# A change to a kernel

A Trainium2 kernel in raw Bass. Each change is traced through the code before it is run; then its result is given, and at the end why.

## The inputs

From the reference program:

~~~python
D_MODEL = 1024
BATCH = 1
SEQ = 1024
DEPTH = 2
CONV_CH = 512
CONV_W = 3
MLA_HEADS = 8
QK_NOPE = 64
QK_ROPE = 32
V_DIM = 64
Q_RANK = 384
KV_RANK = 256
ROPE_THETA = 10000.0
ATTN_BLOCK = 128
EVEN_SPLITS = (CONV_CH, 2 * CONV_CH, 3 * CONV_CH, 3 * CONV_CH + Q_RANK, 3 * CONV_CH + Q_RANK + KV_RANK)
EVEN_IN = 3 * CONV_CH + Q_RANK + KV_RANK + QK_ROPE
EVEN_MIX = CONV_CH + MLA_HEADS * V_DIM
SG_WIDTH = 1024
SG_GROUPS = 8
SG_CHUNK = 128
N_GROUPS = 4
EXP_PER_GROUP = 8
N_EXPERTS = N_GROUPS * EXP_PER_GROUP
TOP_K = 2
D_EXPERT = 512
MOE_BLOCK = 128
PLE_DIM = 256
N_EVEN = (DEPTH + 1) // 2
N_ODD = DEPTH // 2
NORM_EPS = 1e-6
NEG_INF = -1e30
kernel_name = "hybrid_conv_mla_sgmlp_hmoe"
~~~

The reference program's inputs, by name, type and shape:

~~~text
x: float32 [1, 1024, 1024]
p: float32 [2, 1, 1024, 256]
positions: int32 [1, 1024]
norm_mix: float32 [2, 1024]
norm_ffn: float32 [2, 1024]
w_in_e: float32 [1, 1024, 2208]
conv_w: float32 [1, 3, 512]
q_norm: float32 [1, 384]
w_q_up: float32 [1, 384, 768]
kv_norm: float32 [1, 256]
w_kv_up: float32 [1, 256, 1024]
w_out_e: float32 [1, 1024, 1024]
w_in_o: float32 [1, 1024, 2048]
v_norm: float32 [1, 1024]
w_s: float32 [1, 8, 128, 128]
b_s: float32 [1, 8, 128]
w_out_o: float32 [1, 1024, 1024]
w_router_group: float32 [2, 1024, 4]
w_router_expert: float32 [2, 1024, 32]
w_gate: float32 [2, 32, 1024, 512]
w_up: float32 [2, 32, 1024, 512]
w_down: float32 [2, 32, 512, 1024]
norm_ple: float32 [2, 1024]
w_ple_gate: float32 [2, 1024, 1024]
w_ple_proj: float32 [2, 256, 1024]
final_norm: float32 [1024]
~~~

## The kernel

This version passes the check below. Parts that the changes do not touch are left out, as marked.

~~~python
from contextlib import ExitStack
import numpy as np
import concourse.bass as bass
from concourse import mybir
F32 = mybir.dt.float32
F32R = mybir.dt.float32r
I32 = mybir.dt.int32
BF16 = mybir.dt.bfloat16
ALU = mybir.AluOpType
ACT = mybir.ActivationFunctionType
AXX = mybir.AxisListType.X
P = 128
D = 1024
T = 1024
NT = T // P
KD = D // P
# ... lines 17 to 21 left out
H, NOPE, ROPE, VD = 8, 64, 32, 64
DQK = NOPE + ROPE
# ... lines 24 to 26 left out
UNIT = 2048
RING = 6
SPLIT = 4
# ... lines 30 to 38 left out
class Tally:
    def __init__(self, sem):
        self.sem, self.base, self.k = sem, 0, 0
    def inc(self, ins, n=1):
# ... lines 43 to 55 left out
class Count:
    def __init__(self, sem, base):
        self.sem, self.base = sem, base
    def __call__(self, n):
        return self.sem, n + self.base
def program(nc, A, out):
    with ExitStack() as ctx:
# ... lines 63 to 68 left out
        def count(name, total):
            c, at = counts.get(name) or (sem(name), 0)
            counts[name] = c, at + total
            return Count(c, at)
# ... lines 73 to 81 stand in the diff
        causal = keep("causal", [P, P])
        ones_b = keep("ones_b", [P, P], BF16)
# ... lines 84 to 86 left out
        ss = keep("ss", [P, NT])
        rstd = keep("rstd", [P, NT])
# ... lines 89 to 93 left out
        gain = keep("gain", [P, D])
        fence = keep("fence", [P, 10])
        ARENA = top[0]
# ... lines 97 to 102 stand in the diff
                assert self.at <= SBUF_END, (name, self.at - SBUF_END)
                return t
        banks = ctx.enter_context(nc.psum_tensor("banks", [P, 8 * 512], F32))
        def bank(b, n=1):
            return banks[:, b * 512:(b + n) * 512]
# ... lines 108 to 115 left out
        ring_full = [sem(f"ring_full{i}") for i in range(RING)]
        unit_pe = sem("unit_pe")
        unit_dve = sem("unit_dve")
        class Stream:
            def __init__(self):
                self.owner = []
                self.n_pe = self.n_dve = 0
            def dense(self, n):
                first = len(self.owner)
                for _ in range(n):
                    self.n_pe += 1
                    self.owner.append((unit_pe, self.n_pe))
                return first
            def expert(self, n):
                first = len(self.owner)
# ... lines 131 to 134 left out
            def wait_free(self, sp, u):
                if u >= RING:
                    sp.wait_ge(*self.owner[u - RING])
        stream = Stream()
        def full(eng, u):
            eng.wait_ge(ring_full[u % RING], 16 * (u // RING + 1))
        def load_unit(sp, u, src, n, parts=P):
            stream.wait_free(sp, u)
# ... lines 143 to 149 stand in the diff
                self.s_g = count("norm_gain", 16)
                self.s_ss = count("norm_squares", NT)
                self.s_mean = count("norm_mean", 2)
# ... lines 153 to 163 stand in the diff
                sp.dma_start(gain[:], self.gain_row.partition_broadcast(P)).then_inc(self.s_g.sem, 16)
            def sp_store(self, sp):
                for t in range(NT):
                    sp.wait_ge(*self.s_xn(t + 1))
                    sp.dma_start(self.store[t * P:(t + 1) * P, :], self.xn[:, t % self.nbuf, :])\
                      .then_inc(self.s_st[t % self.nbuf].sem, 16)
            def act(self, act, last=None):
                def square(t):
# ... lines 172 to 188 stand in the diff
                    if t >= 1:
                        square(t - 1)
# ... lines 191 to 200 stand in the diff
                    dve.tensor_scalar(rstd[:, 4 * n:4 * n + 4], ss[:, 4 * n:4 * n + 4], 1.0 / D, EPS,
                                      ALU.mult, ALU.add).then_inc(self.s_mean.sem, 1)
# ... lines 203 to 221 stand in the diff
                mean(0)
                last(5)
                invert(0)
                dve.wait_ge(*self.s_g(16))
                scale(0)
                last(6)
                scale(1)
                last(7)
                scale(2)
                mean(1)
# ... lines 232 to 283 stand in the diff
                  .then_inc(s_x[n], 16)
            sp.dma_start(cols[:], A["cols"]).then_inc(s_load, 16)
        def setup_pool(pool):
            pool.memset(ident[:], 0.0).then_inc(pool_chain.sem, 1)
# ... lines 288 to 304 left out
        yt0 = a0("yt", [P, KD, T])
# ... lines 306 to 313 left out
        pt = xt0[:, 4:6, :]
# ... lines 315 to 319 left out
        REG = slice(64, 96)
# ... lines 321 to 331 left out
        s_wh = [sem("s_wh0"), sem("s_wh1")]
# ... lines 333 to 346 left out
        s_yte = sem("s_yte")
        def in_sp(sp):
            sp.dma_start(posi[REG, :], A["positions"].partition_broadcast(32)).then_inc(s_pos, 16)
            for n, (u, w) in enumerate(zip(in_units, IN_W)):
                src = A["w_in_kv"] if n == 1 else A["w_in_e"][4 if n == 0 else n - 2]
# ... lines 352 to 376 left out
        WQ = 3 * DQK
        def head_product(pe, dst, m, hf, b):
            rank, nk, first, step, w = ((cq, 3, 0, DQK, DQK), (ckv, 2, WQ, NOPE, NOPE))[m]
# ... lines 380 to 421 left out
        def in_act(act):
            for g, group in enumerate(GROUPS):
# ... lines 424 to 427 left out
                src = bank(g % 8)
                if group[0] == "in":
# ... lines 430 to 433 left out
                    elif n == 1:
                        dst, src = (ckv[:, b, sl], src) if b < 2 else (rt[REG, 0, sl], src[REG, :])
# ... lines 436 to 586 left out
        def att_pe(pe):
            ahead(pe, s_ptr, s_pv)
            def scores(i, n, last=False):
# ... lines 590 to 597 left out
                for c in range(0, (b + 1) * P, 512):
                    w = min(512, (b + 1) * P - c)
                    dst = bank(2 * (n % 2), 2)[:, c:c + w]
                    last = c + w == (b + 1) * P
# ... lines 602 to 642 left out
        def pt_out(eng, write, parity, s_done, i, n):
            for nn, j0, cnt, g in PT_GROUPS:
                if nn == n and g % 2 == parity:
                    eng.wait_ge(s_ptr, GT * i + (g + 2))
                    eng.wait_ge(s_pv, STEPS * i + (max(n - 1, 0) + 1))
                    write(pt[:, n % 2, j0 * P:(j0 + cnt) * P], bank(4 + g % 2)[:, 0:cnt * P]).then_inc(s_done, 1)
        def att_act(act):
            ahead(act, s_qkv, s_exp, s_pta)
            def exps(i, n):
# ... lines 652 to 656 left out
                act.activation(prob[:, n % 2, 0:w], bank(2 * (n % 2), 2)[:, 0:w], ACT.Exp,
                               bias=lrow[:, 2 * NT + b:2 * NT + b + 1],
                               accum_out=lrow[:, u * NT + b:u * NT + b + 1]).then_inc(s_exp, 1)
            def turn(i, last):
                for n in range(STEPS):
                    u, b = n // NT, n % NT
# ... lines 663 to 668 stand in the diff
            exps(0, 0)
            turns(act, turn)
        def att_dve(dve):
# ... lines 672 to 685 left out
            def turn(i, last):
                for n in range(STEPS):
                    u, b = n // NT, n % NT
# ... lines 689 to 694 stand in the diff
                        rope_step(dve, 1 - u, b - 3)
# ... lines 696 to 704 left out
        def yt_pe(pe):
            pe.wait_ge(s_o, 1 + H * NT)
            for t in range(NT):
                if t >= 2:
                    pe.wait_ge(s_yte, t - 1)
# ... lines 710 to 712 left out
        def yt_act(act):
            for t in range(NT):
                act.wait_ge(s_yt, t + 1)
# ... lines 716 to 738 stand in the diff
                tag = self.tag = f"m{l}_"
                a = Arena(tag)
                self.hi = a("hi", [P, SPLIT, UNIT], F32R)
                self.lo = a("lo", [P, SPLIT, UNIT], F32R)
# ... lines 743 to 748 left out
                self.y = a("y", [P, 2, D])
                self.xf = a("xf", [P, D])
                self.hf = a("hf", [P, F])
# ... lines 752 to 757 stand in the diff
                self.oh = b("oh", [P, 2, NT, E])
# ... lines 759 to 768 left out
                self.iot = b("iot", [P, T // P - 1])
                self.part = b("part", [P, 1])
                self.base = b("base", [P, 2, NT])
                self.q_s = b("q_s", [P, 2 * NT, P], BF16)
# ... lines 773 to 781 stand in the diff
                def S(n, total):
                    return count("moe_" + n, total)
# ... lines 784 to 795 left out
                self.s_of, self.s_ow, self.s_oi, self.s_ox, self.s_op, self.s_oa, self.s_od, self.s_oy = (
                    Count(sem(f"beyond{l}_{n}"), 0)
# ... lines 798 to 802 left out
            def tile(self, t):
                return self.s_comb(2 * t + 2)
# ... lines 805 to 857 left out
            def route_dve(self, dve):
# ... lines 859 to 887 left out
                for k in range(2):
                    m, first, oh = sm[:, 2 + k, :], sm[:, 8 + k, :], self.oh[:, k]
# ... lines 890 to 985 left out
            def full(self, eng, e, r, what, half):
                u, ur = self.unit(e, what, half), self.unit(r, what, half)
                g0, gr = self.first, self.first + self.unit(r, what, half)
                turns = gr // RING + 1
                if isinstance(e, int):
                    eng.wait_ge(ring_full[gr % RING], 16 * turns)
                else:
                    eng.wait_ge(ring_full[gr % RING], (e - r) * 16 + 16 * turns)
# ... lines 994 to 999 left out
            def sp(self, sp):
                self.over_loop(sp, lambda e, r: [self.load(sp, x, rx, w, hf)
                                                 for (x, w), (rx, _) in zip(self.steps(e), self.steps(r))
                                                 for hf in range(2)])
# ... lines 1004 to 1091 left out
                def x_hi(e, r):
                    act.wait_ge(*self.s_xtr(e + 1))
                    if not isinstance(e, int) or e >= 2:
                        act.wait_ge(*self.s_use(self.used(e - 2, "u")))
                    act.activation(self.xh[:, r % 2, :], bank(0, 2), ACT.Copy).then_inc(self.s_xh.sem, 1)
# ... lines 1097 to 1130 left out
            def dve(self, dve):
                def x_lo(e, r):
                    dve.wait_ge(*self.s_xh(e + 1))
                    dve.tensor_tensor(self.xl[:, r % 2, :], bank(0, 2), self.xh[:, r % 2, :].bitcast(F32),
                                      ALU.subtract).then_inc(self.s_xl.sem, 1)
# ... lines 1136 to 1170 left out
            def pool(self, pool):
                def gather(e):
                    self.gather(pool, idx_x[:, e:e + 1], self.xg[:, e % 2, :]).then_inc(self.s_gx[e % 2].sem, 16)
                def store(e):
# ... lines 1175 to 1195 left out
            def beyond_sp(self, sp):
                sp.wait_ge(unit_dve, stream.owner[self.first + 6 * E - 1][1])
                n = self.number(sp)
                with sp.If(n > 0):
                    with sp.Fori(0, n) as j:
                        sp.wait_ge(*self.s_of(j + 1))
                        e = sp.value_load(ov_e[0:1, bass.ds(j, 1)], min_val=0, max_val=E - 1)
                        for m, (w, q) in enumerate((("w_gate", KD), ("w_up", KD), ("w_down", F // P))):
                            src = A[w][self.l].rearrange("e (p q) n -> e p (q n)", q=q)[bass.ds(e, 1)]
# ... lines 1205 to 1275 left out
            def combine_pool(self, pool, rows):
                both = y_dram.rearrange("(k t p) d -> t p k d", k=2, p=P)
                for t in range(NT):
                    if t >= ROWS:
                        pool.wait_ge(*self.s_comb(2 * (t - ROWS + 1)))
                    pool.dma_start(rows[:, t % ROWS, :, :], both[t]).then_inc(self.s_row[t % ROWS].sem, 16)
            def combine_dve(self, dve, rows, t):
                dve.wait_ge(*self.s_row[t % ROWS](16 * (t // ROWS + 1)))
                for k in range(2):
                    if k:
                        dve.wait_ge(*self.s_comb(2 * t + 1))
                    dve.scalar_tensor_tensor(h[:, t, :], rows[:, t % ROWS, k, :],
                                             w_tok[:, k * NT + t:k * NT + t + 1], h[:, t, :],
                                             ALU.mult, ALU.add).then_inc(self.s_comb.sem, 1)
        class Ple:
# ... lines 1291 to 1320 stand in the diff
                for g in range(2 * NT):
                    t, c = divmod(g, 2)
                    if g < 2:
                        full(pe, self.proj_units + c)
# ... lines 1325 to 1331 stand in the diff
                pe.wait_ge(*self.s_pr(2 * NT))
                pe.nop().then_inc(unit_pe, 2)
            def act_proj(self, act, t):
# ... lines 1335 to 1375 stand in the diff
                self.xt = a("xt", [P, KD, T])
                self.ut = a("ut", [P, KD, T])
                self.v = a("v", [P, NT, SG])
                self.ws = a("ws", [P, SGG, P])
                self.bs = a("bs", [P, SGG, P])
                self.tmp = a("tmp", [P, 2, 512])
                self.norm = NormTranspose(A["norm_mix"][1:2, :], self.xt, self.v[:, 0:4, :], ready)
                self.units = [stream.dense(2) for _ in range(4)]
                self.s_ws, self.s_bs, self.s_mask, self.s_u, self.s_ue, self.s_v, self.s_ve, self.s_sq, self.s_r, self.s_vs, self.s_s, self.s_t, self.s_y = (
                    Count(sem("gmlp_" + n), 0) for n in ("ws", "bs", "mask", "u", "ue", "v", "ve", "sq", "r", "vs", "s", "t", "y"))
            def sp(self, sp):
                for c, u in enumerate(self.units):
# ... lines 1388 to 1394 stand in the diff
            def pool(self, pool):
                pool.wait_ge(*self.s_ws(16))
                pool.affine_select(out=self.ws[:], in_=self.ws[:], compare_op=ALU.is_ge, fill=0.0, base=0,
                                   pattern=[[0, SGG], [1, P]], channel_multiplier=-1).then_inc(self.s_mask.sem, 1)
            def pe(self, pe):
# ... lines 1400 to 1437 left out
                for g in range(SGG):
                    for hf in range(2):
# ... lines 1440 to 1446 left out
                        ins.then_inc(self.s_s.sem, 1)
            def act(self, act):
                for g in range(16):
                    b, hf = divmod(g, 2)
                    act.wait_ge(*self.s_u(g + 1))
                    act.activation(self.ut[:, b, hf * 512:(hf + 1) * 512], bank(4 + g % 4),
                                   ACT.Gelu_apprx_tanh).then_inc(self.s_ue.sem, 1)
                for n in range(16):
                    c, t = divmod(n, NT)
                    act.wait_ge(*self.s_v(n + 1))
                    act.activation(self.v[:, t, c * 512:(c + 1) * 512], bank(n % 4),
                                   ACT.Gelu_apprx_tanh).then_inc(self.s_ve.sem, 1)
                act.wait_ge(*self.s_ve(16))
                for t in range(NT):
                    act.activation(self.xt[:, t, :], self.v[:, t, :], ACT.Square,
# ... lines 1462 to 1467 stand in the diff
                dve.wait_ge(*self.s_r(2))
                dve_chain.link(dve, dve.reciprocal(rstd[:], rstd[:]))
# ... lines 1470 to 1474 left out
                for n in range(16):
# ... lines 1476 to 1478 left out
                    dve.wait_ge(*self.s_s(n + 1))
                    dve.scalar_tensor_tensor(tmp.rearrange("p (t c) -> p t c", c=P),
                                             bank(4 + n % 4).rearrange("p (t c) -> p t c", c=P),
                                             cols[:, C_VN + g:C_VN + g + 1],
                                             self.bs[:, g, :].unsqueeze(1).to_broadcast([P, 4, P]),
# ... lines 1484 to 1489 stand in the diff
                self.s_g, self.s_ss, self.s_mean, self.s_root, self.s_o, self.s_out = (
                    Count(sem("final_" + n), 0) for n in ("gain", "squares", "mean", "root", "o", "out"))
            def sp(self, sp):
                sp.wait_ge(*self.prior.s_xn(NT))
                sp.dma_start(gain[:], A["final_norm"].partition_broadcast(P)).then_inc(self.s_g.sem, 16)
                for t in range(NT):
                    sp.wait_ge(*self.s_o(t + 1))
                    sp.dma_start(out[t * P:(t + 1) * P, :], h[:, t, :]).then_inc(self.s_out.sem, 16)
                sp.wait_ge(*self.s_out(16 * NT))
            def act(self, act, last):
                def square(t):
# ... lines 1501 to 1507 stand in the diff
                    act.activation(rstd[:, 4 * n:4 * n + 4], rstd[:, 4 * n:4 * n + 4], ACT.Sqrt)\
                       .then_inc(self.s_root.sem, 1)
# ... lines 1510 to 1517 left out
            def dve(self, dve, last):
                def mean(n):
                    dve.wait_ge(*self.s_ss(4 * n + 4))
                    dve.tensor_scalar(rstd[:, 4 * n:4 * n + 4], ss[:, 4 * n:4 * n + 4], 1.0 / D, EPS,
                                      ALU.mult, ALU.add).then_inc(self.s_mean.sem, 1)
                def scale(n):
                    dve.wait_ge(*self.s_root(n // 4 + 1))
                    if n % 4 == 0:
                        dve_chain.link(dve, dve.reciprocal(rstd[:, n:n + 4], rstd[:, n:n + 4]))
                    dve.scalar_tensor_tensor(h[:, n, :], h[:, n, :], rstd[:, n:n + 1], gain[:],
                                             ALU.mult, ALU.mult).then_inc(self.s_o.sem, 1)
# ... lines 1529 to 1532 left out
                dve.wait_ge(*self.s_g(16))
# ... lines 1534 to 1540 left out
                for t in range(4, NT):
                    scale(t)
# ... lines 1543 to 1549 stand in the diff
        block = ctx.enter_context(nc.Block())
        @block.sync
        def _(sp):
            setup_sp(sp)
# ... lines 1554 to 1560 stand in the diff
                moe.norm.sp_store(sp)
                ple.norm.sp(sp)
                moe.sp(sp)
                moe.beyond_sp(sp)
                ple.sp(sp)
# ... lines 1566 to 1574 stand in the diff
            setup_pool(pool)
            for moe, ple in ((moe0, ple0), (moe1, ple1)):
                moe.iotas(pool)
# ... lines 1578 to 1583 left out
        def _(act):
            norm0.act(act)
            in_act(act)
# ... lines 1587 to 1626 stand in the diff
                pe.wait_ge(s, v)
# ... lines 1628 to 1633 left out
            for moe, ple in ((moe0, ple0), (moe1, ple1)):
                moe.norm.pe(pe)
                moe.route_pe(pe)
# ... lines 1637 to 1643 stand in the diff
                    gate1.pe(pe)
                    out1.pe(pe)
def _panels(w, width):
# ... lines 1647 to 1653 left out
    half = ROPE // 2
# ... lines 1655 to 1691 left out
~~~

## The check

Each version is built for the chip and then run in the instruction-level simulator with its race detector on. The run must end, and the outputs must be finite and agree with the reference within bounds. A version can fail by a data race, a semaphore race, a deadlock, NaN or inf, wrong values, a read of memory that it has not written, or a refusal by the build. The simulator fills memory that was never written with NaN and refuses most reads of bytes that still belong to an earlier tile.

## Change 1, to the kernel above

~~~diff
--- before.py
+++ after.py
@@ -73,9 +73,10 @@
         top = [(nc.sbuf_base + 63) // 64 * 64]
         def keep(name, shape, dt=F32):
             t = nc.alloc_sbuf_tensor_at(name, shape, dt, offset=top[0])
-            top[0] += (int(np.prod(shape[1:])) * 4 + 31) // 32 * 32
+            top[0] += (int(np.prod(shape[1:])) * (2 if dt is BF16 else 4) + 31) // 32 * 32
             return t
         h = keep("h", [P, NT, D])
+        ring_lo = nc.alloc_sbuf_tensor_at("ring_lo", [P, RING, UNIT], F32R, offset=top[0])
         ring = keep("ring", [P, RING, UNIT])
         ident = keep("ident", [P, P])
         ones = keep("ones", [P, P])
@@ -97,6 +98,9 @@
         class Arena:
             def __init__(self, tag):
                 self.tag, self.at = tag, ARENA
+            def go(self, kib):
+                self.at = ARENA + kib * 1024
+                return self
             def __call__(self, name, shape, dt=F32):
                 t = nc.alloc_sbuf_tensor_at(f"{self.tag}_{name}", shape, dt, offset=self.at)
                 self.at += (int(np.prod(shape[1:])) * 4 + 31) // 32 * 32
@@ -143,7 +147,8 @@
             sp.dma_start(ring[:, u % RING, 0:n], src).then_inc(ring_full[u % RING], 16)
         class NormTranspose:
             prior = None
-            def __init__(self, gain_row, xt, xn, ready, store=None):
+            def __init__(self, gain_row, xt, xn, ready, store=None, product=None):
+                self.product = product
                 self.gain_row, self.xt, self.xn, self.ready, self.store = gain_row, xt, xn, ready, store
                 self.prior, NormTranspose.prior = NormTranspose.prior, self
                 self.nbuf = xn.shape[1]
@@ -153,11 +158,11 @@
                 self.s_root = count("norm_root", 2)
                 self.s_xn = count("norm_xn", NT)
                 self.s_tr = count("norm_tr", 2 * NT)
-                self.s_evA = count("norm_evA", NT)
-                self.s_evD = count("norm_evD", NT)
+                if not product:
+                    self.s_evA, self.s_evD = count("norm_evA", NT), count("norm_evD", NT)
+                    self.done = [self.s_evA(NT), self.s_evD(NT)]
                 self.s_st = [count(f"norm_store{i}", 16 * NT // self.nbuf) for i in range(self.nbuf)] \
                     if store is not None else None
-                self.done = [self.s_evA(NT), self.s_evD(NT)]
             def sp(self, sp):
                 if self.prior:
                     sp.wait_ge(*self.prior.s_xn(NT))
@@ -172,17 +177,12 @@
                     act.wait_ge(*self.ready(t))
                     if t:
                         act.wait_ge(*self.s_ss(t))
-                    act.activation(bank(2, 2), h[:, t, :], ACT.Square, accum_out=ss[:, t:t + 1])\
+                    act.activation(bank(6, 2), h[:, t, :], ACT.Square, accum_out=ss[:, t:t + 1])\
                        .then_inc(self.s_ss.sem, 1)
                 def root(n):
                     act.wait_ge(*self.s_mean(n + 1))
                     act.activation(rstd[:, 4 * n:4 * n + 4], rstd[:, 4 * n:4 * n + 4], ACT.Sqrt)\
                        .then_inc(self.s_root.sem, 1)
-                def out(t):
-                    act.wait_ge(*self.s_tr(2 * t + 1))
-                    act.activation(self.xt[:, 0:4, t * P:(t + 1) * P],
-                                   bank(2 * (t % 2)).rearrange("p (k c) -> p k c", c=P),
-                                   ACT.Copy).then_inc(self.s_evA.sem, 1)
                 for t in range(NT):
                     if last:
                         last(t)
@@ -191,10 +191,35 @@
                     if t == 5:
                         root(0)
                 square(NT - 1)
-                out(0)
+                self.out_act(act, 0)
                 root(1)
-                for t in range(1, NT):
-                    out(t)
+                for t in range(1, 2 if self.product else NT):
+                    self.out_act(act, t)
+            def out_act(self, act, t):
+                if self.product:
+                    act.wait_ge(*self.s_tr(2 * t + 2))
+                    self.product.x_hi(act, t, bank(2 * (t % 2), 2))
+                else:
+                    act.wait_ge(*self.s_tr(2 * t + 1))
+                    act.activation(self.xt[:, 0:4, t * P:(t + 1) * P],
+                                   bank(2 * (t % 2)).rearrange("p (k c) -> p k c", c=P),
+                                   ACT.Copy).then_inc(self.s_evA.sem, 1)
+            def out_dve(self, dve, t):
+                if self.product:
+                    self.product.x_lo(dve, t, bank(2 * (t % 2), 2))
+                else:
+                    dve.wait_ge(*self.s_tr(2 * t + 2))
+                    dve.tensor_copy(self.xt[:, 4:8, t * P:(t + 1) * P],
+                                    bank(2 * (t % 2) + 1).rearrange("p (k c) -> p k c", c=P))\
+                       .then_inc(self.s_evD.sem, 1)
+            def scale(self, dve, t):
+                b = t % self.nbuf
+                if t >= self.nbuf:
+                    dve.wait_ge(*self.s_tr(2 * (t - self.nbuf + 1)))
+                    if self.s_st:
+                        dve.wait_ge(*self.s_st[b](16 * (t // self.nbuf)))
+                dve.scalar_tensor_tensor(self.xn[:, b, :], h[:, t, :], rstd[:, t:t + 1], gain[:],
+                                         ALU.mult, ALU.mult).then_inc(self.s_xn.sem, 1)
             def dve(self, dve, last=None):
                 def mean(n):
                     dve.wait_ge(*self.s_ss(4 * n + 4))
@@ -203,19 +228,7 @@
                 def invert(n):
                     dve.wait_ge(*self.s_root(n + 1))
                     dve_chain.link(dve, dve.reciprocal(rstd[:, 4 * n:4 * n + 4], rstd[:, 4 * n:4 * n + 4]))
-                def scale(t):
-                    b = t % self.nbuf
-                    if t >= self.nbuf:
-                        dve.wait_ge(*self.s_tr(2 * (t - self.nbuf + 1)))
-                        if self.s_st:
-                            dve.wait_ge(*self.s_st[b](16 * (t // self.nbuf)))
-                    dve.scalar_tensor_tensor(self.xn[:, b, :], h[:, t, :], rstd[:, t:t + 1], gain[:],
-                                             ALU.mult, ALU.mult).then_inc(self.s_xn.sem, 1)
-                def out(t):
-                    dve.wait_ge(*self.s_tr(2 * t + 2))
-                    dve.tensor_copy(self.xt[:, 4:8, t * P:(t + 1) * P],
-                                    bank(2 * (t % 2) + 1).rearrange("p (k c) -> p k c", c=P))\
-                       .then_inc(self.s_evD.sem, 1)
+                scale, out = (lambda t: self.scale(dve, t)), (lambda t: self.out_dve(dve, t))
                 last = last or (lambda t: None)
                 for t in range(5):
                     last(t)
@@ -232,52 +245,78 @@
                 out(0)
                 scale(3)
                 invert(1)
-                for t in range(1, NT):
+                for t in range(1, 2 if self.product else NT):
                     out(t)
                     if t + 3 < NT:
                         scale(t + 3)
+            def tile_dve(self, dve, t):
+                if t + 2 < NT:
+                    self.out_dve(dve, t + 2)
+                if t + 5 < NT:
+                    self.scale(dve, t + 5)
+            def transposes(self, pe, t):
+                pe.wait_ge(*self.s_xn(t + 1))
+                for half in range(2):
+                    if t >= 2:
+                        pe.wait_ge(*(self.product.s_xl if self.product else (self.s_evA, self.s_evD)[half])(t - 1))
+                    for k in range(4):
+                        ins = pe.transpose(bank(2 * (t % 2) + half)[:, k * P:(k + 1) * P],
+                                           self.xn[:, t % self.nbuf, (4 * half + k) * P:(4 * half + k + 1) * P],
+                                           ident[:])
+                    ins.then_inc(self.s_tr.sem, 1)
             def pe(self, pe):
                 for t in range(NT):
-                    pe.wait_ge(*self.s_xn(t + 1))
-                    if t == 1:
-                        pe.wait_ge(*self.s_ss(NT))
-                    for half in range(2):
-                        if t >= 2:
-                            pe.wait_ge(*(self.s_evA, self.s_evD)[half](t - 1))
-                        for k in range(4):
-                            ins = pe.transpose(bank(2 * (t % 2) + half)[:, k * P:(k + 1) * P],
-                                               self.xn[:, t % self.nbuf, (4 * half + k) * P:(4 * half + k + 1) * P],
-                                               ident[:])
-                        ins.then_inc(self.s_tr.sem, 1)
-        class TokenMajor:
-            def __init__(self, tag, xt, panels, kd, width, first_bank=4, nbanks=4):
-                self.xt, self.panels, self.kd, self.width = xt, panels, kd, width
-                self.units = [stream.dense(2) for _ in panels]
-                self.b0, self.nb = first_bank, nbanks
-                self.n = len(panels) * NT
-                self.s_mm = count("out_mm", self.n)
-                self.s_take = count("out_take", self.n)
+                    self.transposes(pe, t)
+        class TileProduct:
+            def __init__(self, panels, hi, xh, xl, taken):
+                self.panels, self.hi, self.xh, self.xl, self.taken = panels, hi, xh, xl, taken
+                self.first = stream.dense(4)
+                self.s_wh, self.s_wl = count("dense_w_hi", 4), count("dense_w_lo", 4)
+                self.s_xh, self.s_xl = count("dense_x_hi", NT), count("dense_x_lo", NT)
+                self.s_mm = count("dense_mm", 2 * NT)
             def sp(self, sp):
-                for u, src in zip(self.units, self.panels):
-                    for half in range(2):
-                        load_unit(sp, u + half, src[:, half * UNIT:(half + 1) * UNIT], UNIT)
-            def pe(self, pe, ready):
-                for s, v in ready:
-                    pe.wait_ge(s, v)
-                for c, u in enumerate(self.units):
-                    for t in range(NT):
-                        g = c * NT + t
-                        if g >= self.nb:
-                            pe.wait_ge(*self.s_take(g - self.nb + 1))
-                        for k in range(self.kd):
-                            if t == 0 and k % 4 == 0:
-                                full(pe, u + k // 4)
-                            w = ring[:, (u + k // 4) % RING, (k % 4) * 512:(k % 4 + 1) * 512]
-                            ins = pe.matmul(bank(self.b0 + g % self.nb), self.xt[:, k, t * P:(t + 1) * P], w,
-                                            start=(k == 0), stop=(k == self.kd - 1))
-                        ins.then_inc(self.s_mm.sem, 1)
-            def bank_of(self, g):
-                return bank(self.b0 + g % self.nb)
+                for n in range(4):
+                    load_unit(sp, self.first + n, self.panels[n // 2][:, n % 2 * UNIT:(n % 2 + 1) * UNIT], UNIT)
+            def slot(self, n):
+                return (self.first + n) % RING
+            def w_hi(self, act, n):
+                full(act, self.first + n)
+                act.activation(self.hi[n], ring[:, self.slot(n), :], ACT.Copy).then_inc(self.s_wh.sem, 1)
+            def w_lo(self, dve, n):
+                dve.wait_ge(*self.s_wh(n + 1))
+                dve.tensor_tensor(ring_lo[:, self.slot(n), :], ring[:, self.slot(n), :], self.hi[n].bitcast(F32),
+                                  ALU.subtract).then_inc(self.s_wl.sem, 1)
+            def x_hi(self, act, t, src):
+                if t >= 2:
+                    act.wait_ge(*self.s_mm(2 * (t - 1)))
+                act.activation(self.as_(self.xh, t, src), src, ACT.Copy).then_inc(self.s_xh.sem, 1)
+            def x_lo(self, dve, t, src):
+                dve.wait_ge(*self.s_xh(t + 1))
+                dve.tensor_tensor(self.as_(self.xl, t, src), src, self.as_(self.xh, t, src).bitcast(F32),
+                                  ALU.subtract).then_inc(self.s_xl.sem, 1)
+            def as_(self, x, t, src):
+                b = x[:, t % 2, :]
+                return b.rearrange("p (k c) -> p k c", c=P) if len(src.shape) == 3 else b
+            def pe(self, pe, t):
+                pe.wait_ge(*self.s_xl(t + 1))
+                for c in range(2):
+                    if t >= 1:
+                        pe.wait_ge(*self.taken(2 * t + c - 1))
+                    for k in range(KD):
+                        n = 2 * c + k // 4
+                        if t == 0 and k % 4 == 0:
+                            pe.wait_ge(*self.s_wl(n + 1))
+                        xs = slice(k * P, (k + 1) * P)
+                        ws = slice(k % 4 * 512, (k % 4 + 1) * 512)
+                        x_hi, x_lo = self.xh[:, t % 2, xs], self.xl[:, t % 2, xs]
+                        w_hi, w_lo = self.hi[n][:, ws], ring_lo[:, self.slot(n), ws]
+                        pe.matmul(bank(4 + c), x_hi, w_hi, start=(k == 0), stop=False)
+                        pe.matmul(bank(4 + c), x_hi, w_lo, start=False, stop=False)
+                        ins = pe.matmul(bank(4 + c), x_lo, w_hi, start=False, stop=(k == KD - 1))
+                    ins.then_inc(self.s_mm.sem, 1)
+                if t == NT - 1:
+                    pe.wait_ge(*self.s_mm(2 * NT))
+                    pe.nop().then_inc(unit_pe, 4)
         def setup_sp(sp):
             for n in range(4):
                 sp.dma_start(h[:, 2 * n:2 * n + 2, :], A["x"].rearrange("(t p) d -> p t d", p=P)[:, 2 * n:2 * n + 2, :])\
@@ -663,6 +702,8 @@
                     if not (last and n + 1 == STEPS):
                         exps(i, n + 1)
                     pt_out(act, lambda o, x: act.activation(o, x, ACT.Copy), 0, s_pta, i, n)
+                    if last and n in SPLIT_STEPS:
+                        out0.g.w_hi(act, SPLIT_STEPS.index(n))
                     if b < 4 and not (last and u == 1):
                         act.wait_ge(s_proj, 8 * i + (4 * u + b + 1))
                         head_copy(act, bank(FILL[b]), b // 2, b % 2, 1 - u).then_inc(s_qkv, 1)
@@ -689,6 +730,8 @@
                     if not (last and n + 1 == STEPS):
                         row_max(i, n + 1)
                     pt_out(dve, dve.tensor_copy, 1, s_ptd, i, n)
+                    if last and n in SPLIT_STEPS:
+                        out0.g.w_lo(dve, SPLIT_STEPS.index(n))
                     if 3 <= b < 7 and not (last and u == 1):
                         if b == 3:
                             dve.wait_ge(s_qkv, 8 * i + (4 * u + 3))
@@ -716,23 +759,41 @@
                 act.activation(yt0[:, 4:8, t * P:(t + 1) * P], bank(t % 2).rearrange("p (k c) -> p k c", c=P),
                                ACT.Copy).then_inc(s_yte, 1)
         class OutProj:
-            def __init__(self, tag, xt, w, ready):
-                self.g = TokenMajor(tag, xt, [w[c] for c in range(2)], KD, 512)
-                self.ready = ready
-            def sp(self, sp):
-                self.g.sp(sp)
+            def __init__(self, tag, xt, w, hi_at):
+                self.xt = xt
+                a = Arena(tag)
+                hi = [a.go(kib)(f"hi{n}", [P, UNIT], F32R)[:] for n, kib in enumerate(hi_at)]
+                a.go(92)
+                xh, xl = a("xh", [P, 2, D], F32R), a("xl", [P, 2, D], F32R)
+                self.s_take = count("out_take", 2 * NT)
+                self.g = TileProduct([w[0], w[1]], hi, xh, xl, self.s_take)
+            def tile(self, t):
+                return self.s_take(2 * t + 2)
+            def x(self, t):
+                return self.xt[:, :, t * P:(t + 1) * P]
             def pe(self, pe):
-                self.g.pe(pe, self.ready)
-                pe.wait_ge(*self.g.s_mm(self.g.n))
-                pe.nop().then_inc(unit_pe, 4)
-            def tile(self, t):
-                return self.g.s_take(NT + t + 1)
-            def dve(self, dve, c, t):
-                n = c * NT + t
-                dve.wait_ge(*self.g.s_mm(n + 1))
-                dve.tensor_tensor(h[:, t, c * 512:(c + 1) * 512], h[:, t, c * 512:(c + 1) * 512],
-                                  self.g.bank_of(n), ALU.add).then_inc(self.g.s_take.sem, 1)
-        out0 = OutProj("out0", yt0, A["w_out_e"], [(s_yte, NT)])
+                for t in range(NT):
+                    self.g.pe(pe, t)
+            def act(self, act, t):
+                if t + 2 < NT:
+                    self.g.x_hi(act, t + 2, self.x(t + 2))
+            def dve(self, dve, t):
+                for c in range(2):
+                    dve.wait_ge(*self.g.s_mm(2 * t + c + 1))
+                    dve.tensor_tensor(h[:, t, c * 512:(c + 1) * 512], h[:, t, c * 512:(c + 1) * 512],
+                                      bank(4 + c), ALU.add).then_inc(self.s_take.sem, 1)
+                if t + 2 < NT:
+                    self.g.x_lo(dve, t + 2, self.x(t + 2))
+        out0 = OutProj("out0", yt0, A["w_out_e"], (64, 72, 80, 16))
+        SPLIT_STEPS = (NT + 1, NT + 3, NT + 5)
+        def out0_act(act):
+            out0.g.x_hi(act, 0, out0.x(0))
+            out0.g.w_hi(act, 3)
+            out0.g.x_hi(act, 1, out0.x(1))
+        def out0_dve(dve):
+            out0.g.x_lo(dve, 0, out0.x(0))
+            out0.g.w_lo(dve, 3)
+            out0.g.x_lo(dve, 1, out0.x(1))
         class Moe:
             def __init__(self, l, ready):
                 self.l = l
@@ -752,6 +813,8 @@
                 self.ovi = a("ovi", [P, 2], I32)
                 self.xg = a("xg", [P, 2, D])
                 b = Arena(tag + "r")
+                self.xn = b("xn", [P, 4, D])
+                b.go(32)
                 self.xt = b("xt", [P, KD, T])
                 self.lgt = b("lgt", [P, T])
                 self.lg = b("lg", [P, NT, NG + E])
@@ -773,9 +836,7 @@
                 self.q_b = b("q_b", [P, 2 * NT, NB])
                 self.q_v = b("q_v", [P, 2 * NT, 2, NB], BF16)
                 self.tab = b("tab", [P, 3, NB])
-                assert b.at <= ARENA + 64 * 1024
-                b.at = ARENA + 64 * 1024
-                self.xn = b("xn", [P, 4, D])
+                assert b.at <= ARENA + 102 * 1024
                 self.ovc = b("ovc", [P, OVB, E])
                 self.ovf = b("ovf", [P, OVB + 1])
                 self.norm = NormTranspose(A["norm_ffn"][l:l + 1, :], self.xt, self.xn, ready, store=xn_dram)
@@ -1291,30 +1352,30 @@
             def __init__(self, l, ready):
                 a = Arena(f"p{l}")
                 self.l = l
-                self.xt = a("xt", [P, KD, T])
                 self.proj = a("proj", [P, NT, D])
+                xh, xl = a("xh", [P, 2, D], F32R), a("xl", [P, 2, D], F32R)
+                hi = [a(f"hi{n}", [P, UNIT], F32R)[:] for n in range(2)]
                 self.xn = a("xn", [P, 4, D])
                 self.rows = a("rows", [P, ROWS, 2, D])
-                self.sg = self.rows[:, 0, :, :].rearrange("p a (b c) -> p (a b) c", c=512)
                 self.pt = a("pt", [P, 2, T])
-                self.norm = NormTranspose(A["norm_ple"][l:l + 1, :], self.xt, self.xn, ready)
-                self.s_p, self.s_pr, self.s_pro, self.s_g, self.s_sg, self.s_mul, self.s_add = (
+                self.sg = a("sg", [P, 2, 512])
+                a.go(96)
+                hi += [a(f"hi{n}", [P, UNIT], F32R)[:] for n in (2, 3)]
+                self.s_p, self.s_pr, self.s_pro, self.s_sg, self.s_mul, self.s_add = (
                     count("ple_" + n, t) for n, t in (("p", 16), ("proj", 2 * NT), ("proj_out", 2 * NT),
-                                                      ("gate", 2 * NT), ("sigmoid", 2 * NT), ("mul", 2 * NT),
-                                                      ("add", 2 * NT)))
+                                                      ("sigmoid", 2 * NT), ("mul", 2 * NT), ("add", 2 * NT)))
                 self.proj_units = stream.dense(2)
-                self.units = [stream.dense(2) for _ in range(2)]
+                self.g = TileProduct([A["w_ple_gate"][l, c] for c in range(2)], hi, xh, xl, self.s_sg)
+                self.norm = NormTranspose(A["norm_ple"][l:l + 1, :], None, self.xn, ready, product=self.g)
             def tile(self, t):
-                return self.s_add(NT + t + 1)
+                return self.s_add(2 * t + 2)
             def sp(self, sp):
                 load_unit(sp, self.proj_units, A["w_ple_proj"][self.l, 0], 2 * 512)
                 sp.dma_start(self.pt[:], A["p_t"][self.l]).then_inc(self.s_p.sem, 16)
                 load_unit(sp, self.proj_units + 1, A["w_ple_proj"][self.l, 1], 2 * 512)
             def sp_gate(self, sp):
                 sp.wait_ge(*self.s_pr(NT))
-                for c, u in enumerate(self.units):
-                    for half in range(2):
-                        load_unit(sp, u + half, A["w_ple_gate"][self.l, c][:, half * UNIT:(half + 1) * UNIT], UNIT)
+                self.g.sp(sp)
             def pe_proj(self, pe, moe):
                 pe.wait_ge(*moe.s_odone(1))
                 pe.wait_ge(*self.s_p(16))
@@ -1325,7 +1386,7 @@
                     if g >= 4:
                         pe.wait_ge(*self.s_pro(g - 3))
                     for k in range(2):
-                        ins = pe.matmul(bank(4 + g % 4), self.pt[:, k, t * P:(t + 1) * P],
+                        ins = pe.matmul(bank(g % 4), self.pt[:, k, t * P:(t + 1) * P],
                                         ring[:, (self.proj_units + c) % RING, k * 512:(k + 1) * 512],
                                         start=(k == 0), stop=(k == 1))
                     ins.then_inc(self.s_pr.sem, 1)
@@ -1335,41 +1396,40 @@
                 for c in range(2):
                     g = 2 * t + c
                     act.wait_ge(*self.s_pr(g + 1))
-                    act.activation(self.proj[:, t, c * 512:(c + 1) * 512], bank(4 + g % 4), ACT.Copy)\
+                    act.activation(self.proj[:, t, c * 512:(c + 1) * 512], bank(g % 4), ACT.Copy)\
                        .then_inc(self.s_pro.sem, 1)
             def pe(self, pe):
-                for s, v in self.norm.done:
-                    pe.wait_ge(s, v)
-                for c, u in enumerate(self.units):
-                    for t in range(NT):
-                        g = c * NT + t
-                        if g < 4:
-                            pe.wait_ge(*self.s_pro(2 * NT - 3 + g))
-                        else:
-                            pe.wait_ge(*self.s_sg(g - 3))
-                        for k in range(KD):
-                            if t == 0 and k % 4 == 0:
-                                full(pe, u + k // 4)
-                            ins = pe.matmul(bank(4 + g % 4), self.xt[:, k, t * P:(t + 1) * P],
-                                            ring[:, (u + k // 4) % RING, (k % 4) * 512:(k % 4 + 1) * 512],
-                                            start=(k == 0), stop=(k == KD - 1))
-                        ins.then_inc(self.s_g.sem, 1)
-                    pe.wait_ge(*self.s_g((c + 1) * NT))
-                    pe.nop().then_inc(unit_pe, 2)
-            def act(self, act, c, t):
-                g = c * NT + t
-                act.wait_ge(*self.s_g(g + 1))
-                if g >= 4:
-                    act.wait_ge(*self.s_add(g - 3))
-                act.activation(self.sg[:, g % 4, :], bank(4 + g % 4), ACT.Sigmoid).then_inc(self.s_sg.sem, 1)
-            def dve(self, dve, c, t):
-                g = c * NT + t
-                hs = h[:, t, c * 512:(c + 1) * 512]
-                dve.wait_ge(*self.s_sg(g + 1))
-                dve.tensor_tensor(self.sg[:, g % 4, :], self.sg[:, g % 4, :], self.proj[:, t, c * 512:(c + 1) * 512],
-                                  ALU.mult).then_inc(self.s_mul.sem, 1)
-                dve.wait_ge(*self.s_mul(g + 1))
-                dve.tensor_tensor(hs, hs, self.sg[:, g % 4, :], ALU.add).then_inc(self.s_add.sem, 1)
+                pe.wait_ge(*self.s_pro(2 * NT))
+                self.norm.transposes(pe, 0)
+                for t in range(NT):
+                    if t + 1 < NT:
+                        self.norm.transposes(pe, t + 1)
+                    self.g.pe(pe, t)
+            def split_act(self, act):
+                for n in range(4):
+                    self.g.w_hi(act, n)
+            def split_dve(self, dve):
+                for n in range(4):
+                    self.g.w_lo(dve, n)
+            def act(self, act, t):
+                for c in range(2):
+                    g = 2 * t + c
+                    act.wait_ge(*self.g.s_mm(g + 1))
+                    if g >= 2:
+                        act.wait_ge(*self.s_add(g - 1))
+                    act.activation(self.sg[:, c, :], bank(4 + c), ACT.Sigmoid).then_inc(self.s_sg.sem, 1)
+                if t + 2 < NT:
+                    self.norm.out_act(act, t + 2)
+            def dve(self, dve, t):
+                for c in range(2):
+                    g = 2 * t + c
+                    hs = h[:, t, c * 512:(c + 1) * 512]
+                    dve.wait_ge(*self.s_sg(g + 1))
+                    dve.tensor_tensor(self.sg[:, c, :], self.sg[:, c, :], self.proj[:, t, c * 512:(c + 1) * 512],
+                                      ALU.mult).then_inc(self.s_mul.sem, 1)
+                    dve.wait_ge(*self.s_mul(g + 1))
+                    dve.tensor_tensor(hs, hs, self.sg[:, c, :], ALU.add).then_inc(self.s_add.sem, 1)
+                self.norm.tile_dve(dve, t)
         class SpatialGate:
             def __init__(self, ready):
                 a = Arena("mix1")
@@ -1388,7 +1448,7 @@
                     for half in range(2):
                         load_unit(sp, u + half, A["w_in_o"][c][:, half * UNIT:(half + 1) * UNIT], UNIT)
             def sp_small(self, sp):
-                sp.wait_ge(*self.norm.prior.s_tr(2 * NT))
+                sp.wait_ge(*self.norm.prior.product.s_mm(2 * NT))
                 sp.dma_start(self.ws[:], A["w_s_t"]).then_inc(self.s_ws.sem, 16)
                 sp.dma_start(self.bs[:].rearrange("p g t -> p (g t)"), A["b_s"].partition_broadcast(P))\
                   .then_inc(self.s_bs.sem, 16)
@@ -1462,6 +1522,14 @@
                                    accum_out=ss[:, t:t + 1]).then_inc(self.s_sq.sem, 1)
                 act.wait_ge(*self.s_r(1))
                 act.activation(rstd[:], rstd[:], ACT.Sqrt).then_inc(self.s_r.sem, 1)
+                for n in range(2):
+                    out1.g.w_hi(act, n)
+                act.wait_ge(*self.s_s(16))
+                for n in range(2, 4):
+                    out1.g.w_hi(act, n)
+                act.wait_ge(*self.s_y(16))
+                for t in range(2):
+                    out1.g.x_hi(act, t, out1.x(t))
             def dve(self, dve):
                 dve.wait_ge(*self.s_sq(NT))
                 dve.tensor_scalar(rstd[:], ss[:], 1.0 / SG, EPS, ALU.mult, ALU.add).then_inc(self.s_r.sem, 1)
@@ -1484,6 +1552,12 @@
                                              ALU.mult, ALU.add).then_inc(self.s_t.sem, 1)
                     dve.wait_ge(*self.s_t(n + 1))
                     dve.tensor_tensor(uts, uts, tmp, ALU.mult).then_inc(self.s_y.sem, 1)
+                    if n in (0, 8):
+                        out1.g.w_lo(dve, n // 8)
+                for n in range(2):
+                    out1.g.w_lo(dve, n + 2)
+                for t in range(2):
+                    out1.g.x_lo(dve, t, out1.x(t))
         class Final:
             def __init__(self, ready):
                 self.ready, self.prior = ready, NormTranspose.prior
@@ -1501,7 +1575,7 @@
                     act.wait_ge(*self.ready(t))
                     if t:
                         act.wait_ge(*self.s_ss(t))
-                    act.activation(bank(2, 2), h[:, t, :], ACT.Square, accum_out=ss[:, t:t + 1])\
+                    act.activation(bank(6, 2), h[:, t, :], ACT.Square, accum_out=ss[:, t:t + 1])\
                        .then_inc(self.s_ss.sem, 1)
                 def root(n):
                     act.wait_ge(*self.s_mean(n + 1))
@@ -1543,7 +1617,7 @@
         moe0 = Moe(0, out0.tile)
         ple0 = Ple(0, moe0.tile)
         gate1 = SpatialGate(ple0.tile)
-        out1 = OutProj("out1", gate1.ut, A["w_out_o"], [gate1.s_y(16)])
+        out1 = OutProj("out1", gate1.ut, A["w_out_o"], (16, 24, 64, 72))
         moe1 = Moe(1, out1.tile)
         ple1 = Ple(1, moe1.tile)
         final = Final(ple1.tile)
@@ -1554,7 +1628,7 @@
             norm0.sp(sp)
             in_sp(sp)
             att_sp(sp)
-            out0.sp(sp)
+            out0.g.sp(sp)
             for moe, ple in ((moe0, ple0), (moe1, ple1)):
                 moe.norm.sp(sp)
                 moe.route_sp(sp)
@@ -1566,9 +1640,9 @@
                 ple.sp_gate(sp)
                 if moe is moe0:
                     gate1.norm.sp(sp)
+                    gate1.sp(sp)
                     gate1.sp_small(sp)
-                    gate1.sp(sp)
-                    out1.sp(sp)
+                    out1.g.sp(sp)
             final.sp(sp)
         @block.gpsimd
         def _(pool):
@@ -1587,40 +1661,38 @@
             values_out(act, lambda o, x: act.activation(o, x, ACT.Copy), 0, s_va)
             att_act(act)
             yt_act(act)
-            for moe, ple in ((moe0, ple0), (moe1, ple1)):
-                moe.norm.act(act)
+            out0_act(act)
+            for moe, ple, out_proj in ((moe0, ple0, out0), (moe1, ple1, out1)):
+                moe.norm.act(act, lambda t: out_proj.act(act, t))
                 moe.route_act(act)
                 moe.act(act)
                 moe.beyond_act(act)
                 ple.norm.act(act, lambda t: ple.act_proj(act, t))
-                for t in range(NT):
-                    ple.act(act, 0, t)
+                ple.split_act(act)
                 if moe is moe0:
-                    gate1.norm.act(act, lambda t: ple.act(act, 1, t))
+                    gate1.norm.act(act, lambda t: ple.act(act, t))
                     gate1.act(act)
                 else:
-                    final.act(act, lambda t: ple.act(act, 1, t))
+                    final.act(act, lambda t: ple.act(act, t))
         @block.vector
         def _(dve):
             norm0.dve(dve)
             in_dve(dve)
             values_out(dve, dve.tensor_copy, 1, s_vd)
             att_dve(dve)
+            out0_dve(dve)
             for moe, ple, out_proj in ((moe0, ple0, out0), (moe1, ple1, out1)):
-                for t in range(NT):
-                    out_proj.dve(dve, 0, t)
-                moe.norm.dve(dve, lambda t: out_proj.dve(dve, 1, t))
+                moe.norm.dve(dve, lambda t: out_proj.dve(dve, t))
                 moe.route_dve(dve)
                 moe.dve(dve)
                 moe.beyond_dve(dve)
                 ple.norm.dve(dve, lambda t: moe.combine_dve(dve, ple.rows, t))
-                for t in range(NT):
-                    ple.dve(dve, 0, t)
+                ple.split_dve(dve)
                 if moe is moe0:
-                    gate1.norm.dve(dve, lambda t: ple.dve(dve, 1, t))
+                    gate1.norm.dve(dve, lambda t: ple.dve(dve, t))
                     gate1.dve(dve)
                 else:
-                    final.dve(dve, lambda t: ple.dve(dve, 1, t))
+                    final.dve(dve, lambda t: ple.dve(dve, t))
         @block.tensor
         def _(pe):
             for s, v in CONSTS:
@@ -1637,7 +1709,6 @@
                 moe.pe(pe)
                 moe.beyond_pe(pe)
                 ple.pe_proj(pe, moe)
-                ple.norm.pe(pe)
                 ple.pe(pe)
                 if moe is moe0:
                     gate1.norm.pe(pe)
~~~

### Trace

1. Hunks in order.
- `keep` sizes BF16 at 2 bytes. `ring_lo` is an F32R alias at the ring's offset. `Arena.go` sets a position.
- `NormTranspose` gains `product`. Its squares move from banks 2-3 to 6-7, and its steps become methods.
- `TokenMajor` becomes `TileProduct`: hi/lo weights, two-slot `xh`/`xl`, banks 4 and 5, `dense_*` semaphores.
- Attention gets weight splits at steps 9, 11 and 13 of the last turn. `OutProj` is rewritten per tile.
- Moe `xn` moves to 0-16 KiB, `xt` to 32-64 and the route tables above that.
- Ple gets a new layout, the projection in banks 0-3 and the gate through `TileProduct`.
- `SpatialGate` splits out1's operands. `sp_small` now comes after `gate1.sp`. Final's squares use banks 6-7. The queues are re-ordered to match.

2. `ring_lo` is allocated before `keep("ring")`, at the same `top[0]`, and does not advance it. `w_lo` reads `ring` and `hi` and writes the same bytes elementwise, after `s_wh(n+1)`. PE reads it after `s_wl(n+1)`. The slot is released by `nop().then_inc(unit_pe, 4)` after `s_mm(16)`, so the next load cannot overtake.

3. Do unit numbers follow load order? Construction is out0 (4), moe0, ple0 projection (2), ple0 gate (4), gate1 (8), out1 (4), and the SP queue loads in that order. gate1's units 0 and 1 reuse the projection's slots, 2-5 the gate's, and 6 and 7 its own units 0 and 1. Counts `dense_*` have bases 0, 4, 8, 12 for weights in use order. `norm_evA/evD` are skipped only where nothing increments them.

4. Out0 by hand. The removed wait is `(s_yte, NT)` on PE. Is `yt0` complete when `x_hi` reads it? `yt_pe` at t=7 waits `s_yte` for 6, and ACT waits `s_yt(8)`, so tiles 0-5 are complete for `x_hi(0)` and `x_hi(1)`.
For tile 6, `x_hi(6)` waits `s_mm(10)`, which rests on `s_xl(5)` and `s_xh(5)`, an ACT instruction issued after all of `yt_act`. The Trainium skill states ScalarE's queue is strict FIFO, so that later completion covers tiles 6 and 7. The writer of `yt0[:, 0:4]` is left out.

5. Slots of `xh`/`xl`. For t=2, `s_mm(2)` frees slot 0 after both halves of tile 0; for t=7, `s_mm(12)` follows tile 5. `xl` inherits this through `s_xh`. Banks: t=1, c=0 waits `taken(1)`, c=1 waits `taken(2)`; t=7 waits 13 and 14. Each is the exact last reader of its bank. Each bank has one group with `start` on k=0's first matmul only, so no accumulation is cleared midway.

6. Moe norm interleaving. ACT at t=5 runs `x_hi(7)` before `root(0)`. DVE runs `mean(0)` after `last(4)`, needing `s_ss(4)`, and ACT has issued `square(3)` at t=4 after `x_hi(6)`. DVE `last(5)` then needs `s_xh(8)`, already ahead of `root(0)`. No cycle appears.

7. Ple norm with a product. The DVE prologue scales 0-4 and makes `x_lo` 0 and 1; `tile_dve(0)` makes 2 and scales 5; tile 2 scales 7; tile 5 makes 7. PE runs transposes(0), transposes(1), product(0), transposes(2), product(1), and so on.
`scale(7)` waits `s_tr(8)`, transposes(3), issued before product(2) and needing only `s_xl(2)`. `out_act(7)` in ACT tile 5 waits `s_tr(16)`, issued before product(6). Transposes(2) waits `s_xl(1)` for both halves, which follows `s_xh(1)`, so banks 0-1 have been read by both engines.

8. Next norm over the old one. gate1's `scale(0)` writes `v[0]` at 64 KiB, over ple's `xn`, after `last(5)`. That tile ran `out_dve(7)`, which waited `s_xh(8)` and so `s_tr(16)`: all old reads are over. gate1 `mean(1)` rewrites `rstd[4:8]` after `last(7)`, long after ple's `scale(7)`. The gain is reloaded after `s_xn(8)`.

9. Ple space. proj 0-32, xh 32-40, xl 40-48, hi0/1 48-64, xn 64-80, rows from 80 in 8 KiB per ROWS, then pt 8 and sg 4. hi2/hi3 sit at 96-112. Does `sg` collide with a live hi? With ROWS=3, rows end at 104, pt at 112 and sg at 116: hi2 covers row slot 2, hi3 covers pt. With ROWS=2, sg would fall in hi3. ROWS is left out. `square(7)` waits `s_comb(16)` and `act_proj(7)` waits `s_pr(16)`, both before `split_act`, which closes rows and pt.

10. Banks for squares. In the ple norm PE uses 0-3 for projection and transposes and 4-5 for the gate, so 6-7 are ACT's. The removed `s_ss(NT)` wait guarded banks 2-3, no longer written. Before gate1's products in 4-7, `s_xn(5)` already rests on `s_ss(8)`.

11. Out1 overlays. hi0/1 (16-32) lie on `xt[:, 4:8]`, the Square scratch; ACT waits `s_r(1)`, which follows `s_sq(8)`. hi2/3 (64-80) lie on `v[0:4]`, guarded by `s_s(16)`. xh (92-100) covers `v[7]` and `ws`, and xl (100-108) covers `bs` and `tmp`; `s_y(16)` stands before `x_hi(0)`, and `x_lo` follows `s_xh`. `w_lo(0)` at n=0 waits only for ACT after Sqrt, so no loop.

12. `sp_small` after `gate1.sp`: units 6 and 7 wait for gate1's first products, which need neither `ws` nor `bs`. `s_mm(16)` of ple's gate protects hi2/3, on which `ws`/`bs` land.

13. Moe's `xn` at 0-16 now lies under expert `hi` (0-32). The stores of tiles 4-7 read it by DMA. Does the first expert split wait for them? `x_hi` waits `s_xtr`, whose gathered rows come from `xn_dram`; whether the weight split comes behind such a wait is in left-out lines. On DMA order on one queue, the Trainium skill says completion is not FIFO per issuing engine. Open, not shown to fail. Out1's hi0 at 16 is clear of `xn`, and `xt` at 32-64 is written only after PE leaves out1.

14. Operands: F32R outputs from ACT Copy and DVE subtract, PSUM read singly by DVE, with the other input in SBUF; legal, and of the form Moe's `x_lo` already uses.

15. No printed line fails. The riskiest accesses are the Moe `xn` overlay and attention's early hi0-2 at 64-88, whose old tenants are left out. The riskiest printed one, gate1's `v[0]` over ple's `xn`, is closed by `act.wait_ge(*self.s_tr(2 * t + 2))`. A pass is the forecast, a data race the main alternative.

Verdict before the run: it passes the check (chance of passing: 69 in 100).

### Result

The version passed the check.

## Why change 1 passed

A near version failed with a data race:

~~~text
PsumBankConflict: PSUM bank conflict (core 0): PE WRITE(banks) and the earlier Activation READ(banks) both use PSUM bank 0, partitions 0-31, and nothing orders them: the earlier instruction is Activation instruction #578 and engine PE is only synchronized with Activation instructions through #577.
Prior Instruction I-2362 : ACT Activation wait:S[ple_proj]>=13 out=[dt.float32@p0_proj_120_set+6144:[[8192, 128], [1, 512]]] in=[dt.float32@banks_set:[[4096, 128], [1, 512]], 0, 1, 0] func=ActivationFunctionType.Copy  update:S[ple_proj_out]++1
[cut]
~~~

From that version to this one:

~~~diff
--- before.py
+++ after.py
@@ -159,9 +159,9 @@
                 self.s_xn = count("norm_xn", NT)
                 self.s_tr = count("norm_tr", 2 * NT)
-                self.s_evA = count("norm_evA", NT)
-                self.s_evD = count("norm_evD", NT)
+                if not product:
+                    self.s_evA, self.s_evD = count("norm_evA", NT), count("norm_evD", NT)
+                    self.done = [self.s_evA(NT), self.s_evD(NT)]
                 self.s_st = [count(f"norm_store{i}", 16 * NT // self.nbuf) for i in range(self.nbuf)] \
                     if store is not None else None
-                self.done = [self.s_evA(NT), self.s_evD(NT)]
             def sp(self, sp):
                 if self.prior:
@@ -1710,5 +1710,4 @@
                 moe.beyond_pe(pe)
                 ple.pe_proj(pe, moe)
-                ple.norm.pe(pe)
                 ple.pe(pe)
                 if moe is moe0:
~~~

The weak spot is PSUM banks 0 to 3 in the Ple stage. The change moves the projection there (`bank(g % 4)`), where the norm's transposes also write. Earlier the projection sat in `bank(4 + g % 4)`, apart from them, and the gate waited on `self.s_pro(2 * NT - 3 + g)`.

Now `ple.pe` opens with `pe.wait_ge(*self.s_pro(2 * NT))`, so all 16 ACT copies finish before `self.norm.transposes(pe, 0)`.

The near version still called `ple.norm.pe(pe)` first. The transposes of its first two tiles wait only on `s_xn`. The message's ACT copy waits `S[ple_proj]>=13`, so g=12, bank 0. The last projection group, g=15, makes PE wait only for `s_pro(12)`. `s_xn(1)` rests on `root(0)`, which ACT issues after `act_proj(5)` (g=10, 11) and before `act_proj(6)`, so it does not cover g=12 either. The PE writer can only be tile 0's transposes, since the next ones into bank 0, tile 2's, wait on `s_xl(1)`, which follows every projection copy. The extra call would also have stalled at tile 4 on `s_xl(3)`, which needs `s_mm(2)` from products not yet issued (not run). The other hunk is a separate repair: the near version reserved `norm_evA` and `norm_evD` counts for product norms that never increment them, so gate1's norm would have waited for counts that never come (not run).

The rule, from the message and the Trainium skill's PSUM page, is that two engines on one bank and quadrant must be ordered; the page says the chip raises an error instead of stalling.

The trace in hindsight. The forecast was right, but no step closes the place where the near version broke. Step 10 has PE using "0-3 for projection and transposes" and asks only about ACT's squares in 6-7. Step 7 begins at transposes(0) without `s_pro(2 * NT)`, the wait that orders the 16 projection reads before it.

Step 7 is false in "needing only `s_xl(2)`": transposes(3) also waits `s_xn(4)`, which the DVE prologue supplies. Step 12 is loose in "hi2/3, on which `ws`/`bs` land": `ws` is 96-100 KiB and `bs` 100-104, both on hi2 (96-104); hi3 is 104-112.

Step 4's writer of `yt0[:, 0:4]`, steps 9 and 13 and the attention overlay in step 15 rested on left-out lines. The pass reports no fault there in the simulator; it does not show which lines close them.

To carry over. When a change moves one stage's PSUM output into banks that the next stage writes, check that the writer waits for the last evacuating copy, not only for its own inputs, and that no older call issues those writes ahead of that wait.
